# A change to a kernel

A Trainium2 kernel in Tile for eight cores. Each change is traced through the code before it is run; then its result is given, and at the end why.

## The inputs

From the reference program:

~~~python
D_MODEL = 2048
BATCH = 1
SEQ = 256
DEPTH = 2
HEAD_DIM = 64
N_Q_HEADS = 16
N_KV_HEADS = 4
Q_PER_KV = N_Q_HEADS // N_KV_HEADS
ATTN_WIDTH = N_Q_HEADS * HEAD_DIM
KV_WIDTH = N_KV_HEADS * HEAD_DIM
WINDOW = 128
BLOCK = 128
ROPE_THETA = 10000.0
SGU_GROUPS = 8
SGU_GROUP_DIM = 128
SGU_WIDTH = SGU_GROUPS * SGU_GROUP_DIM
CHUNK = 128
N_BRANCHES = 2
D_FF = ((-(-8 * D_MODEL // 3) + 255) // 256) * 256
IN_WIDTH = ATTN_WIDTH + 2 * KV_WIDTH + 2 * SGU_WIDTH + N_BRANCHES * D_MODEL
EPS = 1e-6
kernel_name = "hybrid_gated_swa_sgu_block"
_drawn_inputs = setup_float32
def setup_float32(seed: int = 0) -> dict:
    key = jax.random.key(0)
    ks = jax.random.split(key, 17)
    D = D_MODEL
    def nrm(k, shape, scale):
        return jax.random.normal(k, shape, jnp.float32) * scale
    return {
        "x": nrm(ks[0], (BATCH, SEQ, D), 1.0),
        "mix_norm": 1.0 + nrm(ks[1], (DEPTH, D), 0.02),
        "w_in": nrm(ks[2], (DEPTH, D, IN_WIDTH), D ** -0.5),
        "q_norm": 1.0 + nrm(ks[3], (DEPTH, HEAD_DIM), 0.02),
        "k_norm": 1.0 + nrm(ks[4], (DEPTH, HEAD_DIM), 0.02),
        "sinks": nrm(ks[5], (DEPTH, N_Q_HEADS), 0.5),
        "sgu_ln_g": 1.0 + nrm(ks[6], (DEPTH, SGU_WIDTH), 0.02),
        "sgu_ln_b": nrm(ks[7], (DEPTH, SGU_WIDTH), 0.02),
        "w_spatial": nrm(ks[8], (DEPTH, SGU_GROUPS, CHUNK, CHUNK), 0.5 * CHUNK ** -0.5),
        "b_spatial": 1.0 + nrm(ks[9], (DEPTH, SGU_GROUPS, CHUNK), 0.02),
        "w_attn_branch": nrm(ks[10], (DEPTH, ATTN_WIDTH, D), ATTN_WIDTH ** -0.5),
        "w_sgu_branch": nrm(ks[11], (DEPTH, SGU_WIDTH, D), SGU_WIDTH ** -0.5),
        "w_out": nrm(ks[12], (DEPTH, D, D), D ** -0.5),
        "ffn_norm": 1.0 + nrm(ks[13], (DEPTH, D), 0.02),
        "w_gate": nrm(ks[14], (DEPTH, D, D_FF), D ** -0.5),
        "w_up": nrm(ks[15], (DEPTH, D, D_FF), D ** -0.5),
        "w_down": nrm(ks[16], (DEPTH, D_FF, D), D_FF ** -0.5),
    }
def setup_float32(seed=0):
    import zlib
    import numpy as np
    out = dict(_drawn_inputs(seed))
    spreads = {}
    factors = {'mix_norm': 4.044,
     'q_norm': 8.0,
     'k_norm': 8.0,
     'sinks': 197.044,
     'sgu_ln_g': 24.456,
     'sgu_ln_b': 24.146,
     'b_spatial': 5.525,
     'ffn_norm': 10.292}
    for name, (base, spread) in spreads.items():
        noise = np.random.default_rng([zlib.crc32(name.encode()), seed]).standard_normal(out[name].shape)
        drawn = base * np.exp(spread * noise) if base else spread * noise
        out[name] = __import__('jax').numpy.asarray(drawn.astype(out[name].dtype))
    for name, factor in factors.items():
        out[name] = (out[name] * factor).astype(out[name].dtype)
    return out
def setup_inputs():
    return {k: jnp.asarray(v).astype(jnp.bfloat16) for k, v in setup_float32(0).items()}
~~~

## The kernel

This version passes the check below. Parts that the changes do not touch are left out, as marked.

~~~python
import math
import re
import numpy as np
import ml_dtypes
import concourse.bass as bass
from concourse import mybir
A3 = ("core_a", "core_b", "hbm")
BF = mybir.dt.bfloat16
F32 = mybir.dt.float32
I32 = mybir.dt.int32
U16 = mybir.dt.uint16
ALU = mybir.AluOpType
AF = mybir.ActivationFunctionType
AX = mybir.AxisListType
EPS = 1e-6
ALL = [list(range(8))]
GELU_C = math.sqrt(0.044715)
GELU_K = math.sqrt(2.0 / math.pi)
FFCH = ((0, 384), (384, 320))
def input_shard_spec():
    return {
        "sgu_ln_g": (None, A3),
# ... lines 23 to 49 left out
def kernel(tc, ins, outs):
    nc = tc.nc
    out = outs[0]
    consts_d = nc.inline_tensor(_tables().view(np.uint16), name="c_tables")
    V, S, G, T = nc.vector, nc.scalar, nc.gpsimd, nc.tensor
    SYNC = mybir.DependencyInfo(mybir.DependencyClass.Sync, mybir.DependencyReason.DATA)
    with tc.sbuf_pool(name="wp", bufs=1) as wp, tc.sbuf_pool(name="cp", bufs=1) as cp, \
# ... lines 57 to 59 left out
        pid = nc.sync.partition_id()
# ... lines 61 to 63 left out
        def wload(o, i):
            d = nc.sync.dma_start(out=o, in_=i)
            shape = i.shape
            us = 2.0 * float(np.prod(shape)) / 333e3 * (2 if shape[-1] < 256 else 1)
            ahead = 0.0
            for e, t in reversed(chain):
                ahead += t
                if ahead >= pace[0]:
                    tc.add_manual_dep(d.ins, e.ins.name, SYNC, reason="pace")
                    break
            chain.append((d, us))
            return d
        mhalf = cp.tile([128, 3], F32, name="mhalf")
        G.memset(mhalf[:], -0.5)
        consts = cp.tile([128, 896], U16, name="consts")
        S.dma_start(out=consts[:, 0:128], in_=consts_d[:, 0:128])
        g0r = cp.tile([16, 128], BF, name="g0r")
        S.dma_start(out=g0r[:], in_=ins["mix_norm"][0, :].rearrange("(t p) -> t p", p=128))
        gcr = cp.tile([6, 128], BF, name="gcr")
        xt = []
        for h in range(2):
            t = xp.tile([128, 2048], BF, name=f"xt{h}")
            wload(t[:], ins["x"][0, 128 * h:128 * h + 128, :])
            xt.append(t)
        ident = consts[:, 0:128].bitcast(BF)
# ... lines 89 to 91 left out
        def bload(src, shape, name, q=G):
            n = int(np.prod(shape))
            t = cp.tile([128, n], BF, name=name)
            q.dma_start(out=t[:], in_=src.partition_broadcast(128))
            if len(shape) == 1:
                return t
            return [t[:, i * shape[1]:(i + 1) * shape[1]] for i in range(shape[0])]
        qw = bload(ins["q_norm"][:, :].flatten(), (2, 64), "qw")
        kw = bload(ins["k_norm"][:, :].flatten(), (2, 64), "kw")
        lg, lb, snk = [], [], []
        w_sp = cp.tile([128, 2, 128], BF, name="w_sp")
        bs = cp.tile([128, 2], BF, name="bs")
        def load_tables():
            nc.sync.dma_start(out=consts[:, 128:640], in_=consts_d[:, 128:640])
        def load_small():
            nc.sync.dma_start(out=consts[:, 640:896], in_=consts_d[:, 640:896])
            snk.extend(bload(ins["sinks"][:, :].flatten(), (2, 2), "snk", nc.sync))
            nc.sync.dma_start(out=w_sp[:], in_=ins["w_spatial"][:, 0].rearrange("l i j -> i l j"))
            lg.extend(bload(ins["sgu_ln_g"][:, :].flatten(), (2, 128), "lg", nc.sync))
            lb.extend(bload(ins["sgu_ln_b"][:, :].flatten(), (2, 128), "lb", nc.sync))
            nc.sync.dma_start(out=gcr[0:4, :], in_=ins["ffn_norm"][:, :].rearrange("l (t p) -> (l t) p", p=128))
            nc.sync.dma_start(out=gcr[4:6, :], in_=ins["mix_norm"][1, bass.ds(pid * 256, 256)].rearrange("(t p) -> t p", p=128))
            nc.sync.dma_start(out=bs[:], in_=ins["b_spatial"][:, 0, :].rearrange("l i -> i l"))
        wd5 = wp.tile([128, 2048], BF, name="wd_5")
        V.memset(wd5[64:128, :], 0.0)
        hTt = [sp.tile([128, 6, 128], BF, name=f"hT{h}") for h in range(2)]
        for h in range(2):
            V.memset(hTt[h][64:128, 5, :], 0.0)
        wsT = []
        W = {}
        def load_mix(l):
            wi = ins["w_in"][l].rearrange("(t p) c -> p t c", p=128)
            w1 = []
            for kh in range(2):
                t = wp.tile([128, 8, 512], BF, name=f"w1_{kh}")
                ks = slice(8 * kh, 8 * kh + 8)
                for q in range(2):
                    kq, kd = slice(8 * kh + 4 * q, 8 * kh + 4 * q + 4), slice(4 * q, 4 * q + 4)
                    wload(t[:, kd, 0:128], wi[:, kq, bass.ds(pid * 128, 128)])
                    wload(t[:, kd, 128:192], wi[:, kq, bass.ds((pid // 2) * 64 + 1024, 64)])
                    wload(t[:, kd, 192:256], wi[:, kq, bass.ds((pid // 2) * 64 + 1280, 64)])
                    wload(t[:, kd, 256:384], wi[:, kq, bass.ds(pid * 128 + 1536, 128)])
                    wload(t[:, kd, 384:512], wi[:, kq, bass.ds(pid * 128 + 2560, 128)])
                    if l == 0 and kh == 0 and q == 0:
                        load_tables()
                w1.append(t)
            if l == 0:
                load_small()
            wg = []
            for kh in range(2):
                t = wp.tile([128, 8, 512], BF, name=f"wg_{kh}")
                for q in range(4):
                    kq, kd = slice(8 * kh + 2 * q, 8 * kh + 2 * q + 2), slice(2 * q, 2 * q + 2)
                    wload(t[:, kd, 0:256], wi[:, kq, bass.ds(pid * 256 + 3584, 256)])
                    wload(t[:, kd, 256:512], wi[:, kq, bass.ds(pid * 256 + 5632, 256)])
                wg.append(t)
            wa = wp.tile([128, 8, 256], BF, name="wa")
            for q in range(3):
                ks = slice(3 * q, min(3 * q + 3, 8))
                wload(wa[:, ks], ins["w_attn_branch"][l].rearrange("(t p) c -> p t c", p=128)[:, ks])
            ws = wp.tile([128, 8, 256], BF, name="ws")
            for q in range(3):
                ks = slice(3 * q, min(3 * q + 3, 8))
                wload(ws[:, ks], ins["w_sgu_branch"][l].rearrange("(t p) c -> p t c", p=128)[:, ks])
            wo = []
            wov = ins["w_out"][l].rearrange("(t p) c -> p t c", p=128)
            for kh in range(2):
                t = wp.tile([128, 8, 256], BF, name=f"wo_{kh}")
                for q in range(3):
                    k0, k1 = 3 * q, min(3 * q + 3, 8)
                    wload(t[:, k0:k1], wov[:, 8 * kh + k0:8 * kh + k1, :])
                wo.append(t)
            W[l] = dict(w1=w1, wg=wg, wa=wa, ws=ws, wo=wo)
        def load_gu(l):
            wgt, wup = [], []
            gv = ins["w_gate"][l].rearrange("(t p) c -> p t c", p=128)
            uv = ins["w_up"][l].rearrange("(t p) c -> p t c", p=128)
            for q in range(4):
                t = wp.tile([128, 4, 704], BF, name=f"wgt_{q}")
                u = wp.tile([128, 4, 704], BF, name=f"wup_{q}")
                for z in range(4):
                    wload(t[:, z], gv[:, 4 * q + z, :])
                    wload(u[:, z], uv[:, 4 * q + z, :])
                wgt.append(t)
                wup.append(u)
            W[l].update(wgt=wgt, wup=wup)
        def load_down(l):
            wd = [wp.tile([128, 2048], BF, name=f"wd_{q}") for q in range(5)] + [wd5]
            for z in range(2):
                for q in range(6):
                    n = 128 if q < 5 else 64
                    zs = slice(1024 * z, 1024 * z + 1024)
                    wload(wd[q][0:n, zs], ins["w_down"][l, 128 * q:128 * q + n, zs])
            W[l].update(wd=wd)
        def rms(ssq, tag):
            m = sp.tile([128, 1], F32, name="m_" + tag)
            G.tensor_scalar(m[:], ssq, 1.0 / 2048.0, EPS, ALU.mult, ALU.add)
            r = sp.tile([128, 1], F32, name="r_" + tag)
            G.tensor_tensor(r[:], m[:], mhalf[:, 0:1], ALU.pow)
            return m, r
        e1s = [xp.tile([128, 2, 128], BF, name=f"e1s{h}") for h in range(2)]
        e1d = [xp.tile([128, 8, 2, 128], BF, name=f"e1d{h}") for h in range(2)]
        e2s = [xp.tile([128, 2, 128], BF, name=f"e2s{h}") for h in range(2)]
        e2d = [xp.tile([128, 8, 2, 128], BF, name=f"e2d{h}") for h in range(2)]
        e3s = [xp.tile([128, 264], BF, name=f"e3s{h}") for h in range(2)]
        e3d = [xp.tile([128, 8, 264], BF, name=f"e3d{h}") for h in range(2)]
        e4s = xt
        e4d = e1d
        e5s = [xp.tile([128, 264], BF, name=f"e5s{h}") for h in range(2)]
        e5d = [xp.tile([128, 8, 264], BF, name=f"e5d{h}") for h in range(2)]
        shared = [t[:].bitcast(U16) if t.shape[-1] == 264 else t[:] for d in (e1d, e2d, e3d, e5d) for t in d]
        with tc.collective(replica_groups=ALL, shared_outs=shared, sems=21) as cc:
            sems = list(cc.sems)
            for h in range(2):
                G.memset(e3s[h][:], 0.0)
                G.memset(e5s[h][:], 0.0)
            g0p = pt.tile([128, 16], BF, name="ptr")
            T.transpose(g0p[:], g0r[:], ident[0:16, 0:16])
            g0 = cp.tile([128, 16], F32, name="g0")
            V.tensor_copy(g0[:], g0p[:])
# ... lines 212 to 217 left out
            for h in range(2):
                for q in range(4):
                    p = pt.tile([128, 4, 128], BF, name="ptr")
# ... lines 221 to 231 left out
                ssq = sp.tile([128, 1], F32, name=f"ssq0{h}")
                S.activation(sq, xt[h][:], AF.Square, accum_out=ssq[:])
                mr0.append(rms(ssq[:], f"x{h}"))
                t = xp.tile([128, 256], F32, name=f"xown{h}")
# ... lines 236 to 238 left out
            gcol = cp.tile([128, 6], F32, name="gcol")
            tril = cp.tile([128, 128], BF, name="tril")
            bsft = cp.tile([128, 2], F32, name="bsft")
            def small_consts(l):
                if l == 0:
                    G.tensor_copy(bsft[:], bs[:])
                t = cp.tile([128, 2], F32, name=f"nsnk{l}")
                G.tensor_scalar(t[:], snk[l], -1.0, None, ALU.mult)
                nsnk.append(t)
                bsf.append(bsft[:, l:l + 1])
            def rope_tables(l):
                cl, sl = [], []
                for h in range(2):
                    ct = cp.tile([128, 3, 64], F32, name=f"ct{h}")
                    st = cp.tile([128, 3, 64], F32, name=f"st{h}")
                    for j0, n, w in ((0, 2, qw[l]), (2, 1, kw[l])):
                        bc = lambda a: a.unsqueeze(1).broadcast_to([128, n, a.shape[-1]])
                        G.tensor_tensor(ct[:, j0:j0 + n, :], bc(rope[:, h, 0:64]), bc(w), ALU.mult)
                        G.tensor_tensor(st[:, j0:j0 + n, 0:32], bc(rope[:, h, 64:96]), bc(w[:, 32:64]), ALU.mult)
                        G.tensor_tensor(st[:, j0:j0 + n, 32:64], bc(rope[:, h, 96:128]), bc(w[:, 0:32]), ALU.mult)
                    cl.append(ct)
                    sl.append(st)
                CT.append(cl)
                ST.append(sl)
            def spatial_mask(l):
                wm = sp.tile([128, 128], BF, name="wspm")
                if l == 0:
                    G.tensor_scalar(tril[:], mask_a, -1.0, None, ALU.is_ge)
                G.tensor_tensor(wm[:], w_sp[:, l, :], tril[:], ALU.mult)
                return wm
            def spatial(l, wm):
                p = pt.tile([128, 128], BF, name="ptr")
                T.transpose(p[:], wm[:], ident)
                t = cp.tile([128, 128], BF, name=f"wsT{l}")
                S.activation(t[:], p[:], AF.Copy)
                wsT.append(t)
            def exchange(dst, src, h, **kw):
                recv = sems.pop(0)
                inc = cc.remote_dma_broadcast_einops(dst, src, remote_sem=recv, **kw)
                cc.wait_inc(recv, inc, acquire=[dst])
            def norm_columns():
                p = pt.tile([128, 6], BF, name="ptr")
                T.transpose(p[:], gcr[:], ident[0:6, 0:6])
                V.tensor_copy(gcol[:], p[:])
            def x_ready(h, j0, es, ed, add):
                xg = sp.tile([128, 256], BF, name=f"xgn{h}")
                V.tensor_tensor(xg[:], x_own[h][:], add, ALU.add)
                sq = sp.tile([128, 256], BF, name="sqn")
# ... lines 287 to 289 left out
                p = pt.tile([128, 2, 128], BF, name="ptr")
                for j in range(2):
                    T.transpose(p[:, j, :], xg[:, 128 * j:128 * j + 128], ident)
                V.tensor_tensor(es[h][:, 0:256].rearrange("p (a b) -> p a b", a=2), p[:],
                                gcol[:, j0:j0 + 2].unsqueeze(2).broadcast_to([128, 2, 128]), ALU.mult)
                exchange(ed[h][:].bitcast(U16), es[h][:].bitcast(U16), h, repeat="R p f -> S p R f")
            def norm_stat(ed, h, tag):
                s = sp.tile([128, 1], F32, name="ss_" + tag)
                v = ed[h][:, :, 256:258].bitcast(F32).rearrange("p a b -> p (a b)")
                V.tensor_reduce(s[:], v, AX.X, ALU.add)
                return rms(s[:], tag)
            st = {}
            def xk(h, k):
                return e5d[h][:, k // 2, 128 * (k % 2):128 * (k % 2) + 128]
            def s1(l, h):
                w = W[l]["w1"]
                p = pb.tile([128, 512], F32, name="pbig")
                d = st[l, h] = dict(p=p)
                for k in range(16):
                    T.matmul(p[:], lhsT=xk(h, k), rhs=w[k // 8][:, k % 8, :], start=k == 0, stop=k == 15)
                    if k % 4 == 3:
                        yield
                    if k == 7:
                        m, r = mr0[h] if l == 0 else norm_stat(e5d, h, f"a{h}")
                        d["r"] = r
                        sq = d["sq"] = sp.tile([128, 3, 65], F32, name=f"sqk{h}")
                        G.tensor_scalar(sq[:, :, 64], m[:].broadcast_to([128, 3]), 64.0 * EPS, None, ALU.mult)
                        d["rc"] = sp.tile([128, 1], F32, name=f"rc{h}")
                        G.tensor_scalar(d["rc"][:], r[:], GELU_C, None, ALU.mult)
                        d["hr"] = sp.tile([128, 1], F32, name=f"hr{h}")
                        G.tensor_scalar(d["hr"][:], r[:], 0.5, None, ALU.mult)
            def mixer(l, h):
                d = st[l, h]
                p, r, sq = d["p"], d["r"], d["sq"]
                ct, sn = CT[l][h], ST[l][h]
                nb = 1 + h
                nk = 128 * nb
                S.activation(sq[:, :, 0:64], p[:, 0:192].rearrange("p (a b) -> p a b", a=3), AF.Square)
                ss = sp.tile([128, 3], F32, name=f"ssk{h}")
                V.tensor_reduce(ss[:], sq[:], AX.X, ALU.add)
                rs = sp.tile([128, 3], F32, name=f"rs{h}")
                G.tensor_tensor(rs[:, 2:3], ss[:, 2:3], mhalf[:, 0:1], ALU.pow)
                G.tensor_tensor(rs[:, 0:2], ss[:, 0:2], mhalf[:, 0:2], ALU.pow)
                rp = sp.tile([128, 2], F32, name=f"rp{h}")
                G.tensor_scalar(rp[:], rs[:, 0:2], 0.125, None, ALU.mult)
                rn = sp.tile([128, 2], F32, name=f"rn{h}")
                G.tensor_scalar(rn[:], rs[:, 0:2], -0.125, None, ALU.mult)
                pq = p[:, 0:192].rearrange("p (a b) -> p a b", a=3)
                qa = sp.tile([128, 3, 64], F32, name=f"qa{h}")
                V.tensor_tensor(qa[:], pq, ct[:], ALU.mult)
                qb = sp.tile([128, 3, 64], F32, name=f"qb{h}")
                V.tensor_tensor(qb[:, :, 0:32], pq[:, :, 32:64], sn[:, :, 0:32], ALU.mult)
                V.tensor_tensor(qb[:, :, 32:64], pq[:, :, 0:32], sn[:, :, 32:64], ALU.mult)
                yield
                V.tensor_tensor(qa[:, 2, :], qa[:, 2, :], qb[:, 2, :], ALU.add)
                qr = sp.tile([128, 3, 64], BF, name=f"qr{h}")
                V.tensor_tensor(qr[:, 0:2, :], qa[:, 0:2, :], qb[:, 0:2, :], ALU.add)
                yield
                c2 = sp.tile([128, 256], F32, name=f"c2{h}")
                S.activation(qr[:, 2, :], qa[:, 2, :], AF.Copy, scale=rs[:, 2:3])
                S.activation(c2[:], p[:, 256:512], AF.Square, scale=d["rc"][:])
                yield
                z = sp.tile([128, 256], F32, name=f"z{h}")
                S.activation(z[:], p[:, 256:512], AF.Copy, scale=r[:])
                v = sp.tile([128, 64], BF, name=f"vt{h}")
                S.activation(v[:], p[:, 192:256], AF.Copy, scale=r[:])
                d["v"] = v
                yield
                tp = pt.tile([128, 3, 128], BF, name="ptr")
                for j in range(3):
                    T.transpose(tp[0:64, j, :], qr[:, j, :], ident)
                qk = sp.tile([64, 3, 128], BF, name=f"qkT{h}")
                V.tensor_copy(qk[:], tp[0:64])
                d["qk"] = qk
                sc = pt.tile([128, 2, nk], F32, name="ptr")
                T.matmul(sc[:], lhsT=ident, rhs=(mask_a, mask_b)[h].unsqueeze(1).broadcast_to([128, 2, nk]),
                         start=True, stop=False, skip_group_check=True)
                yield
                V.scalar_tensor_tensor(c2[:], c2[:], 1.0, z[:], ALU.add, ALU.mult)
                S.activation(c2[:], c2[:], AF.Tanh, scale=GELU_K)
                yield
                for hd in range(2):
                    for b in range(nb):
                        T.matmul(sc[:, hd, 128 * b:128 * b + 128], lhsT=qk[:, hd, :],
                                 rhs=st[l, h - nb + 1 + b]["qk"][:, 2, :],
                                 start=False, stop=True, skip_group_check=True)
                mx = sp.tile([128, 2], F32, name=f"mx{h}")
                V.tensor_reduce(mx[:], sc[:], AX.X, ALU.max)
                nm = sp.tile([128, 2], F32, name=f"nm{h}")
                V.tensor_tensor(nm[:], mx[:], rn[:], ALU.mult)
                yield
                V.tensor_tensor(nm[:], nm[:], nsnk[l][:], ALU.min)
                pr = sp.tile([128, 2, nk], BF, name=f"pr{h}")
                den = sp.tile([128, 2], F32, name=f"den{h}")
                es = sp.tile([128, 2], F32, name=f"es{h}")
                for hd in range(2):
                    S.activation(pr[:, hd, :], sc[:, hd, :], AF.Exp, bias=nm[:, hd:hd + 1], scale=rp[:, hd:hd + 1],
                                 accum_out=den[:, hd:hd + 1])
                V.tensor_tensor(es[:], nm[:], nsnk[l][:], ALU.subtract)
                S.activation(es[:], es[:], AF.Exp)
                gl = sp.tile([128, 256], F32, name=f"gl{h}")
                V.scalar_tensor_tensor(gl[:, 128:256], c2[:, 128:256], 1.0, z[:, 128:256], ALU.add, ALU.mult)
                bn = sp.tile([128, 6], F32, name=f"bn{h}")
                V.bn_stats(bn[:], gl[:, 128:256])
                mv = sp.tile([128, 2], F32, name=f"mv{h}")
                V.bn_aggr(mv[:], bn[:])
                lr = sp.tile([128, 1], F32, name=f"lr{h}")
                G.tensor_scalar(lr[:], mv[:, 1:2], 4.0 * EPS, None, ALU.add)
                G.tensor_tensor(lr[:], lr[:], mhalf[:, 0:1], ALU.pow)
                vc = gl[:, 128:256]
                V.scalar_tensor_tensor(vc, gl[:, 128:256], mv[:, 0:1], lg[l], ALU.subtract, ALU.mult)
                yield
                V.tensor_tensor(den[:], den[:], es[:], ALU.add)
                V.reciprocal(den[:], den[:])
                for hd in range(2):
                    V.tensor_scalar(pr[:, hd, :], pr[:, hd, :], den[:, hd:hd + 1], None, ALU.mult)
                yield
                vn = sp.tile([128, 128], BF, name=f"vn{h}")
                V.scalar_tensor_tensor(vn[:], vc, lr[:], lb[l], ALU.mult, ALU.add)
                sps = pt.tile([128, 128], F32, name="ptr")
                T.matmul(sps[:], lhsT=wsT[l][:], rhs=vn[:], start=True, stop=True)
                V.scalar_tensor_tensor(gl[:, 0:128], c2[:, 0:128], 1.0, z[:, 0:128], ALU.add, ALU.mult)
                yield
                tp = pt.tile([128, 2, nk], BF, name="ptr")
                for hd in range(2):
                    for b in range(nb):
                        T.transpose(tp[:, hd, 128 * b:128 * b + 128], pr[:, hd, 128 * b:128 * b + 128], ident)
                pT = sp.tile([128, 2, nk], BF, name=f"pT{h}")
                V.tensor_copy(pT[:], tp[:])
                yield
                so = sp.tile([128, 128], BF, name=f"so{h}")
                V.scalar_tensor_tensor(so[:], sps[:], bsf[l], gl[:, 0:128], ALU.add, ALU.mult)
                op = pt.tile([128, 128], F32, name="ptr")
                for hd in range(2):
                    for b in range(nb):
                        T.matmul(op[64 * hd:64 * hd + 64, :], lhsT=st[l, h - nb + 1 + b]["v"][:],
                                 rhs=pT[:, hd, 128 * b:128 * b + 128], start=b == 0, stop=b == nb - 1)
                tq = pt.tile([128, 128], BF, name="ptr")
                T.transpose(tq[:], so[:], ident)
                V.tensor_copy(e1s[h][:, 0, :], op[:])
                S.activation(e1s[h][:, 1, :], tq[:], AF.Copy, scale=0.5)
                exchange(e1d[h][:], e1s[h][:], h, repeat="R p a f -> S p R a f")
            def gates(l, h):
                w = W[l]["wg"]
                p = pb.tile([128, 512], F32, name="pbig")
                for k in range(16):
                    T.matmul(p[:], lhsT=xk(h, k), rhs=w[k // 8][:, k % 8, :], start=k == 0, stop=k == 15)
                    if k % 2 == 1 and k < 15:
                        yield
                t = sp.tile([128, 512], F32, name=f"tg{h}")
                S.activation(t[:], p[:], AF.Tanh, scale=st[l, h]["hr"][:])
                st[l, h]["tg"] = t
            def s2(l, h):
                w, tg = W[l], st[l, h]["tg"]
                mg = sp.tile([128, 2, 256], BF, name=f"mg{h}")
                for j in range(2):
                    p = pt.tile([128, 256], F32, name="ptr")
# ... lines 447 to 453 left out
                tp = pt.tile([128, 2, 128], F32, name="ptr")
# ... lines 455 to 459 left out
            def s3(l, h):
                w = W[l]
                p = pt.tile([128, 256], F32, name="ptr")
                for k in range(16):
                    T.matmul(p[:], lhsT=e2d[h][:, k // 2, k % 2, :], rhs=w["wo"][k // 8][:, k % 8, :],
                             start=k == 0, stop=k == 15)
                yield
                yield from x_ready(h, 2 * l, e3s, e3d, p[:])
            def s4(l, h):
# ... lines 469 to 471 left out
                def flip(i):
                    c0, n = FFCH[i]
                    k0, nf = c0 // 128, n // 128
                    hb = hbs[i]
                    tp = pt.tile([128, 3, 128], BF, name="ptr")
                    for j in range(nf):
                        T.transpose(tp[:, j, :], hb[:, 128 * j:128 * j + 128], ident)
                    if n % 128:
                        T.transpose(tp[0:64, nf, :], hb[:, 128 * nf:128 * nf + 64], ident)
                    S.activation(t6[:, k0:k0 + nf, :], tp[:, 0:nf, :], AF.Copy)
                    if n % 128:
                        V.tensor_copy(t6[0:64, k0 + nf, :], tp[0:64, nf, :])
                order = ((0, 0, 12), (1, 0, 12), (0, 12, 16), (1, 12, 16)) if l == h == 0 else ((0, 0, 16), (1, 0, 16))
                ps = {}
                for i, k0, k1 in order:
                    c0, n = FFCH[i]
                    if i not in ps:
                        ps[i] = [pt.tile([128, n], F32, name="ptr") if (l, h, i) == (0, 1, 0) else pb.tile([128, n], F32, name="pbig")
                                 for _ in range(2)]
                    for k in range(k0, k1):
# ... lines 492 to 494 left out
                        if i == 0 and k == 7:
                            _, r = norm_stat(e3d, h, f"f{h}")
                            hr = sp.tile([128, 1], F32, name=f"fr{h}")
                            G.tensor_scalar(hr[:], r[:], 0.5, None, ALU.mult)
                            hr2 = sp.tile([128, 1], F32, name=f"fr2{h}")
                            G.tensor_tensor(hr2[:], hr[:], r[:], ALU.mult)
                        if i == 1 and k == (13 if l == h == 0 else 11):
                            flip(0)
                        if k % 2 == 1 and k < 15:
                            yield
                    if k1 == 16:
                        t = sq2.tile([128, 384], F32, name="fft")[:, 0:n]
                        S.activation(t, ps[i][0][:], AF.Tanh, scale=hr[:])
                        V.scalar_tensor_tensor(t, t, 1.0, ps[i][0][:], ALU.add, ALU.mult)
                        hb = sq2.tile([128, n], BF, name=f"ffh{h}{c0}")
                        V.scalar_tensor_tensor(hb[:], t, hr2[:], ps[i][1][:], ALU.mult, ALU.mult)
                        hbs.append(hb)
                        yield
                flip(1)
                st[l, h]["hT"] = t6
            def s5(l, h):
                w, hT = W[l], hTt[h]
                last = l == 1 and h == 1
                for c in range(4):
                    p = pb.tile([128, 512], F32, name="pbig")
                    for k in range(6):
                        rhs = w["wd"][k][:, 512 * c:512 * c + 512]
                        if last:
                            rhs = w["wd"][k][:].rearrange("p (s z f) -> p z s f", s=8, z=2)[:, c // 2, 4 * (c % 2):4 * (c % 2) + 4]
                        T.matmul(p[:], lhsT=hT[:, k, :], rhs=rhs, start=k == 0, stop=k == 5)
                        if k == 2:
                            yield
                    if c % 2 or (l == 0 and h == 1):
                        S.activation(e4s[h][:, 512 * c:512 * c + 512], p[:], AF.Copy)
                    else:
                        V.tensor_copy(e4s[h][:, 512 * c:512 * c + 512], p[:])
                    if last and c % 2:
                        z = c // 2
                        exchange(e4d[h][:].rearrange("p r a f -> p a r f")[:, z], e4s[h][:, 1024 * z:1024 * z + 1024].rearrange("p (s c) -> p s c", s=8), h,
                                 rearrange="R p S c -> S p R c")
                    if c < 3:
                        yield
                if not last:
                    exchange(e4d[h][:].rearrange("p r a f -> p r (a f)"), e4s[h][:].rearrange("p (s c) -> p s c", s=8), h,
                             rearrange="R p S c -> S p R c")
            def s6(l, h):
                if l == 1 and h == 0:
                    p = sp.tile([128, 256], F32, name="c20")
                    V.tensor_reduce(p[:], e4d[h][:].rearrange("p r a f -> p (a f) r"), AX.X, ALU.add)
                elif l == 1:
                    p = pt.tile([128, 256], F32, name="ptr")
# ... lines 546 to 550 left out
                else:
                    p = pt.tile([128, 256], F32, name="ptr")
                    for k in range(8):
                        T.matmul(p[:], lhsT=ident, rhs=e4d[h][:, k].rearrange("p a f -> p (a f)"), start=k == 0, stop=k == 7)
                if l == 0:
                    yield
                    yield from x_ready(h, 4, e5s, e5d, p[:])
                else:
                    o = e2s[h]
                    V.tensor_tensor(o[:].rearrange("p a b -> p (a b)"), x_own[h][:], p[:], ALU.add)
                    exchange(e2d[h][:], o[:], h, repeat="R p a f -> S p R a f")
                    nc.sync.dma_start(out=out[0, 128 * h:128 * h + 128, :],
                                      in_=e2d[h][:].rearrange("p r a f -> p (r a f)"))
                yield
            rope_tables(0)
            kinds = dict(S1=s1, MX=mixer, G=gates, S2=s2, S3=s3, S4=s4, S5=s5, S6=s6)
            live = {}
            def warm(n):
                p = pb.tile([128, 512], F32, name="pbig")
                for _ in range(n):
                    T.matmul(p[:], lhsT=ident, rhs=xt[0][:, 0:512], start=True, stop=True)
            def go(plan):
                for tok in plan.split():
                    if tok[0] == "D":
                        warm(int(tok[1:]))
                        continue
                    kind, l, h, n = re.fullmatch(r"(S\d|MX|G)([01])([AB])(\d*)", tok).groups()
                    key = kind, int(l), "AB".index(h)
                    if key not in live:
                        live[key] = kinds[kind](*key[1:])
                    for _ in range(int(n) if n else 99):
                        if next(live[key], "end") == "end":
                            break
            E = mybir.EngineType
            with tc.manual_schedule(engines={E.PE, E.DVE, E.Activation, E.Pool}):
                go("S10A1 S10B1 S10A1 S10B1 S10A1 S10B1 S10A MX0A2")
                wm = spatial_mask(0)
                small_consts(0)
                go("S10B MX0B1 MX0A2 D3 MX0A1 MX0B1 MX0A1")
                spatial(0, wm)
                small_consts(1)
                go("D2 MX0A2 MX0B1 G0A4 MX0B2 MX0A3 G0A1 MX0A MX0B2 G0A2 MX0B1 G0A MX0B1 S20A1 MX0B1 S20A1 MX0B1 S20A MX0B G0B")
                norm_columns()
                rope_tables(1)
                go("S30A2 S20B1 S30A S20B1 S20B")
                pace[0] = 2.4
                load_mix(1)
                go("S40A4 S30B2 S40A2 S30B S40A7 S40B1 S40A1 S40B2 S40A2 S40B3 S40A S50A S40B5")
                wm = spatial_mask(1)
                go("S60A2 S40B2 S60A S40B3")
                pace[0] = 2.4
                load_gu(1)
                go("S50B1 S11A2 S40B S11A MX1A2")
                spatial(1, wm)
                go("MX1A2 S50B1 G1A1 MX1A2 S50B1 MX1A2 S50B2 MX1A1 S50B1 MX1A2 G1A1 MX1A S50B")
                pace[0] = 1.9
                load_down(1)
                go("G1A S21A2 S60B1 S21A S60B1 S60B D6 S31A2 S11B1 S31A S11B")
                go("MX1B4 S41A2 G1B1 MX1B2 S41A1 MX1B1 MX1B1 S41A3 MX1B1 MX1B1 MX1B1 S41A1 MX1B S41A1 G1B S21B2 S41A1 S21B S41A7"
                   " S31B2 S41A S51A1 S31B S51A5 S41B16 S51A S41B S51B4 S61A S51B S61B")
~~~

## The check

Each version is built for the chip and then run in the instruction-level simulator with its race detector on. The run must end, and the outputs must be finite and agree with the reference within bounds. A version can fail by a data race, a semaphore race, a deadlock, NaN or inf, wrong values, a read of memory that it has not written, or a refusal by the build. The simulator fills memory that was never written with NaN and refuses most reads of bytes that still belong to an earlier tile. Tile gives a tile its slot at its first write; tiles of one tag take their slots in the order in which the code first writes them, while other ready work may be reordered; a deadlock over slots is found when the kernel is built. The race detector takes semaphore waits and drains, with what follows from them, as order. Queue order serves between TensorE's matmuls and transposes, except in the row-tile case below; on another engine it does not order a compute instruction's write after an earlier compute instruction's read, whatever the distance. It also counts as data races, when nothing orders them, two engines on one PSUM bank and 32-partition quadrant, reads included; two matmuls from different row tiles of one tiling mode into one bank and quadrant; and two Pool instructions in which different Q7 cores both read or both write the same 16 partitions, the cores being counted from each operand's start partition. A wait on an engine's compute instruction covers its earlier compute instructions. Most reads of SBUF or PSUM bytes last written under another tensor's name are refused, padding included.

## Change 1, to the kernel above

~~~diff
--- before.py
+++ after.py
@@ -104,7 +104,6 @@
         def load_tables():
             nc.sync.dma_start(out=consts[:, 128:640], in_=consts_d[:, 128:640])
         def load_small():
-            nc.sync.dma_start(out=consts[:, 640:896], in_=consts_d[:, 640:896])
             snk.extend(bload(ins["sinks"][:, :].flatten(), (2, 2), "snk", nc.sync))
             nc.sync.dma_start(out=w_sp[:], in_=ins["w_spatial"][:, 0].rearrange("l i j -> i l j"))
             lg.extend(bload(ins["sgu_ln_g"][:, :].flatten(), (2, 128), "lg", nc.sync))
@@ -121,22 +120,19 @@
         W = {}
         def load_mix(l):
             wi = ins["w_in"][l].rearrange("(t p) c -> p t c", p=128)
-            w1 = []
-            for kh in range(2):
-                t = wp.tile([128, 8, 512], BF, name=f"w1_{kh}")
-                ks = slice(8 * kh, 8 * kh + 8)
-                for q in range(2):
-                    kq, kd = slice(8 * kh + 4 * q, 8 * kh + 4 * q + 4), slice(4 * q, 4 * q + 4)
-                    wload(t[:, kd, 0:128], wi[:, kq, bass.ds(pid * 128, 128)])
-                    wload(t[:, kd, 128:192], wi[:, kq, bass.ds((pid // 2) * 64 + 1024, 64)])
-                    wload(t[:, kd, 192:256], wi[:, kq, bass.ds((pid // 2) * 64 + 1280, 64)])
-                    wload(t[:, kd, 256:384], wi[:, kq, bass.ds(pid * 128 + 1536, 128)])
-                    wload(t[:, kd, 384:512], wi[:, kq, bass.ds(pid * 128 + 2560, 128)])
-                    if l == 0 and kh == 0 and q == 0:
+            w1 = [wp.tile([128, 8, 512], BF, name=f"w1_{kh}") for kh in range(2)]
+            qkv = ((0, 128, pid * 128), (128, 64, (pid // 2) * 64 + 1024), (192, 64, (pid // 2) * 64 + 1280))
+            uv = ((256, 128, pid * 128 + 1536), (384, 128, pid * 128 + 2560))
+            for part in (qkv, uv):
+                for q in range(4):
+                    for c, n, src in part:
+                        wload(w1[q // 2][:, 4 * (q % 2):4 * (q % 2) + 4, c:c + n], wi[:, 4 * q:4 * q + 4, bass.ds(src, n)])
+                    if l == 0 and part is qkv and q == 0:
                         load_tables()
-                w1.append(t)
-            if l == 0:
-                load_small()
+                    if l == 0 and part is uv and q == 0:
+                        load_small()
+                if l == 0 and part is qkv:
+                    nc.sync.dma_start(out=consts[:, 640:896], in_=consts_d[:, 640:896])
             wg = []
             for kh in range(2):
                 t = wp.tile([128, 8, 512], BF, name=f"wg_{kh}")
@@ -200,7 +196,7 @@
         e5s = [xp.tile([128, 264], BF, name=f"e5s{h}") for h in range(2)]
         e5d = [xp.tile([128, 8, 264], BF, name=f"e5d{h}") for h in range(2)]
         shared = [t[:].bitcast(U16) if t.shape[-1] == 264 else t[:] for d in (e1d, e2d, e3d, e5d) for t in d]
-        with tc.collective(replica_groups=ALL, shared_outs=shared, sems=21) as cc:
+        with tc.collective(replica_groups=ALL, shared_outs=shared, sems=25) as cc:
             sems = list(cc.sems)
             for h in range(2):
                 G.memset(e3s[h][:], 0.0)
@@ -303,10 +299,10 @@
                 return e5d[h][:, k // 2, 128 * (k % 2):128 * (k % 2) + 128]
             def s1(l, h):
                 w = W[l]["w1"]
-                p = pb.tile([128, 512], F32, name="pbig")
+                p = pb.tile([128, 256], F32, name="pbig")
                 d = st[l, h] = dict(p=p)
                 for k in range(16):
-                    T.matmul(p[:], lhsT=xk(h, k), rhs=w[k // 8][:, k % 8, :], start=k == 0, stop=k == 15)
+                    T.matmul(p[:], lhsT=xk(h, k), rhs=w[k // 8][:, k % 8, 0:256], start=k == 0, stop=k == 15)
                     if k % 4 == 3:
                         yield
                     if k == 7:
@@ -318,7 +314,50 @@
                         G.tensor_scalar(d["rc"][:], r[:], GELU_C, None, ALU.mult)
                         d["hr"] = sp.tile([128, 1], F32, name=f"hr{h}")
                         G.tensor_scalar(d["hr"][:], r[:], 0.5, None, ALU.mult)
-            def mixer(l, h):
+            def s1z(l, h):
+                w = W[l]["w1"]
+                p = pb.tile([128, 256], F32, name="pbig")
+                st[l, h]["pz"] = p
+                for k in range(16):
+                    T.matmul(p[:], lhsT=xk(h, k), rhs=w[k // 8][:, k % 8, 256:512], start=k == 0, stop=k == 15)
+                    if k % 4 == 3:
+                        yield
+            def sgu(l, h):
+                d = st[l, h]
+                p, r = d["pz"], d["r"]
+                c2 = sp.tile([128, 256], F32, name=f"c2{h}")
+                S.activation(c2[:], p[:], AF.Square, scale=d["rc"][:])
+                z = sp.tile([128, 256], F32, name=f"z{h}")
+                S.activation(z[:], p[:], AF.Copy, scale=r[:])
+                yield
+                V.scalar_tensor_tensor(c2[:], c2[:], 1.0, z[:], ALU.add, ALU.mult)
+                S.activation(c2[:], c2[:], AF.Tanh, scale=GELU_K)
+                yield
+                gl = sp.tile([128, 256], F32, name=f"gl{h}")
+                V.scalar_tensor_tensor(gl[:, 128:256], c2[:, 128:256], 1.0, z[:, 128:256], ALU.add, ALU.mult)
+                bn = sp.tile([128, 6], F32, name=f"bn{h}")
+                V.bn_stats(bn[:], gl[:, 128:256])
+                mv = sp.tile([128, 2], F32, name=f"mv{h}")
+                V.bn_aggr(mv[:], bn[:])
+                lr = sp.tile([128, 1], F32, name=f"lr{h}")
+                G.tensor_scalar(lr[:], mv[:, 1:2], 4.0 * EPS, None, ALU.add)
+                G.tensor_tensor(lr[:], lr[:], mhalf[:, 0:1], ALU.pow)
+                vc = gl[:, 128:256]
+                V.scalar_tensor_tensor(vc, gl[:, 128:256], mv[:, 0:1], lg[l], ALU.subtract, ALU.mult)
+                V.scalar_tensor_tensor(gl[:, 0:128], c2[:, 0:128], 1.0, z[:, 0:128], ALU.add, ALU.mult)
+                yield
+                vn = sp.tile([128, 128], BF, name=f"vn{h}")
+                V.scalar_tensor_tensor(vn[:], vc, lr[:], lb[l], ALU.mult, ALU.add)
+                sps = pt.tile([128, 128], F32, name="ptr")
+                T.matmul(sps[:], lhsT=wsT[l][:], rhs=vn[:], start=True, stop=True)
+                yield
+                so = sp.tile([128, 128], BF, name=f"so{h}")
+                V.scalar_tensor_tensor(so[:], sps[:], bsf[l], gl[:, 0:128], ALU.add, ALU.mult)
+                tq = pt.tile([128, 128], BF, name="ptr")
+                T.transpose(tq[:], so[:], ident)
+                S.activation(e1s[h][:, 1, :], tq[:], AF.Copy, scale=0.5)
+                exchange(e1d[h][:, :, 1, :], e1s[h][:, 1, :], h, repeat="R p f -> S p R f")
+            def attn(l, h):
                 d = st[l, h]
                 p, r, sq = d["p"], d["r"], d["sq"]
                 ct, sn = CT[l][h], ST[l][h]
@@ -345,12 +384,8 @@
                 qr = sp.tile([128, 3, 64], BF, name=f"qr{h}")
                 V.tensor_tensor(qr[:, 0:2, :], qa[:, 0:2, :], qb[:, 0:2, :], ALU.add)
                 yield
-                c2 = sp.tile([128, 256], F32, name=f"c2{h}")
                 S.activation(qr[:, 2, :], qa[:, 2, :], AF.Copy, scale=rs[:, 2:3])
-                S.activation(c2[:], p[:, 256:512], AF.Square, scale=d["rc"][:])
-                yield
-                z = sp.tile([128, 256], F32, name=f"z{h}")
-                S.activation(z[:], p[:, 256:512], AF.Copy, scale=r[:])
+                yield
                 v = sp.tile([128, 64], BF, name=f"vt{h}")
                 S.activation(v[:], p[:, 192:256], AF.Copy, scale=r[:])
                 d["v"] = v
@@ -365,9 +400,6 @@
                 T.matmul(sc[:], lhsT=ident, rhs=(mask_a, mask_b)[h].unsqueeze(1).broadcast_to([128, 2, nk]),
                          start=True, stop=False, skip_group_check=True)
                 yield
-                V.scalar_tensor_tensor(c2[:], c2[:], 1.0, z[:], ALU.add, ALU.mult)
-                S.activation(c2[:], c2[:], AF.Tanh, scale=GELU_K)
-                yield
                 for hd in range(2):
                     for b in range(nb):
                         T.matmul(sc[:, hd, 128 * b:128 * b + 128], lhsT=qk[:, hd, :],
@@ -387,28 +419,11 @@
                                  accum_out=den[:, hd:hd + 1])
                 V.tensor_tensor(es[:], nm[:], nsnk[l][:], ALU.subtract)
                 S.activation(es[:], es[:], AF.Exp)
-                gl = sp.tile([128, 256], F32, name=f"gl{h}")
-                V.scalar_tensor_tensor(gl[:, 128:256], c2[:, 128:256], 1.0, z[:, 128:256], ALU.add, ALU.mult)
-                bn = sp.tile([128, 6], F32, name=f"bn{h}")
-                V.bn_stats(bn[:], gl[:, 128:256])
-                mv = sp.tile([128, 2], F32, name=f"mv{h}")
-                V.bn_aggr(mv[:], bn[:])
-                lr = sp.tile([128, 1], F32, name=f"lr{h}")
-                G.tensor_scalar(lr[:], mv[:, 1:2], 4.0 * EPS, None, ALU.add)
-                G.tensor_tensor(lr[:], lr[:], mhalf[:, 0:1], ALU.pow)
-                vc = gl[:, 128:256]
-                V.scalar_tensor_tensor(vc, gl[:, 128:256], mv[:, 0:1], lg[l], ALU.subtract, ALU.mult)
                 yield
                 V.tensor_tensor(den[:], den[:], es[:], ALU.add)
                 V.reciprocal(den[:], den[:])
                 for hd in range(2):
                     V.tensor_scalar(pr[:, hd, :], pr[:, hd, :], den[:, hd:hd + 1], None, ALU.mult)
-                yield
-                vn = sp.tile([128, 128], BF, name=f"vn{h}")
-                V.scalar_tensor_tensor(vn[:], vc, lr[:], lb[l], ALU.mult, ALU.add)
-                sps = pt.tile([128, 128], F32, name="ptr")
-                T.matmul(sps[:], lhsT=wsT[l][:], rhs=vn[:], start=True, stop=True)
-                V.scalar_tensor_tensor(gl[:, 0:128], c2[:, 0:128], 1.0, z[:, 0:128], ALU.add, ALU.mult)
                 yield
                 tp = pt.tile([128, 2, nk], BF, name="ptr")
                 for hd in range(2):
@@ -417,18 +432,13 @@
                 pT = sp.tile([128, 2, nk], BF, name=f"pT{h}")
                 V.tensor_copy(pT[:], tp[:])
                 yield
-                so = sp.tile([128, 128], BF, name=f"so{h}")
-                V.scalar_tensor_tensor(so[:], sps[:], bsf[l], gl[:, 0:128], ALU.add, ALU.mult)
                 op = pt.tile([128, 128], F32, name="ptr")
                 for hd in range(2):
                     for b in range(nb):
                         T.matmul(op[64 * hd:64 * hd + 64, :], lhsT=st[l, h - nb + 1 + b]["v"][:],
                                  rhs=pT[:, hd, 128 * b:128 * b + 128], start=b == 0, stop=b == nb - 1)
-                tq = pt.tile([128, 128], BF, name="ptr")
-                T.transpose(tq[:], so[:], ident)
                 V.tensor_copy(e1s[h][:, 0, :], op[:])
-                S.activation(e1s[h][:, 1, :], tq[:], AF.Copy, scale=0.5)
-                exchange(e1d[h][:], e1s[h][:], h, repeat="R p a f -> S p R a f")
+                exchange(e1d[h][:, :, 0, :], e1s[h][:, 0, :], h, repeat="R p f -> S p R f")
             def gates(l, h):
                 w = W[l]["wg"]
                 p = pb.tile([128, 512], F32, name="pbig")
@@ -481,7 +491,8 @@
                     S.activation(t6[:, k0:k0 + nf, :], tp[:, 0:nf, :], AF.Copy)
                     if n % 128:
                         V.tensor_copy(t6[0:64, k0 + nf, :], tp[0:64, nf, :])
-                order = ((0, 0, 12), (1, 0, 12), (0, 12, 16), (1, 12, 16)) if l == h == 0 else ((0, 0, 16), (1, 0, 16))
+                outer = l == h == 0
+                order = [(i, k, k + 2) for k in range(0, 16, 2) for i in range(2)] if outer else [(0, 0, 16), (1, 0, 16)]
                 ps = {}
                 for i, k0, k1 in order:
                     c0, n = FFCH[i]
@@ -498,7 +509,7 @@
                             G.tensor_scalar(hr[:], r[:], 0.5, None, ALU.mult)
                             hr2 = sp.tile([128, 1], F32, name=f"fr2{h}")
                             G.tensor_tensor(hr2[:], hr[:], r[:], ALU.mult)
-                        if i == 1 and k == (13 if l == h == 0 else 11):
+                        if i == 1 and k == 11 and not outer:
                             flip(0)
                         if k % 2 == 1 and k < 15:
                             yield
@@ -563,10 +574,10 @@
                                       in_=e2d[h][:].rearrange("p r a f -> p (r a f)"))
                 yield
             rope_tables(0)
-            kinds = dict(S1=s1, MX=mixer, G=gates, S2=s2, S3=s3, S4=s4, S5=s5, S6=s6)
+            kinds = dict(S1=s1, SZ=s1z, AT=attn, SG=sgu, G=gates, S2=s2, S3=s3, S4=s4, S5=s5, S6=s6)
             live = {}
             def warm(n):
-                p = pb.tile([128, 512], F32, name="pbig")
+                p = pt.tile([128, 512], F32, name="ptr")
                 for _ in range(n):
                     T.matmul(p[:], lhsT=ident, rhs=xt[0][:, 0:512], start=True, stop=True)
             def go(plan):
@@ -574,7 +585,7 @@
                     if tok[0] == "D":
                         warm(int(tok[1:]))
                         continue
-                    kind, l, h, n = re.fullmatch(r"(S\d|MX|G)([01])([AB])(\d*)", tok).groups()
+                    kind, l, h, n = re.fullmatch(r"(S\d|SZ|AT|SG|G)([01])([AB])(\d*)", tok).groups()
                     key = kind, int(l), "AB".index(h)
                     if key not in live:
                         live[key] = kinds[kind](*key[1:])
@@ -583,28 +594,29 @@
                             break
             E = mybir.EngineType
             with tc.manual_schedule(engines={E.PE, E.DVE, E.Activation, E.Pool}):
-                go("S10A1 S10B1 S10A1 S10B1 S10A1 S10B1 S10A MX0A2")
+                go("S10A1 S10B1 S10A1 S10B1 S10A1 S10B1 S10A AT0A2 S10B")
                 wm = spatial_mask(0)
                 small_consts(0)
-                go("S10B MX0B1 MX0A2 D3 MX0A1 MX0B1 MX0A1")
+                go("AT0B1 SZ0A1 SZ0B1 AT0A2 AT0B1 AT0A1 SZ0A1 SZ0B1 AT0B2 AT0A1 AT0B1")
                 spatial(0, wm)
                 small_consts(1)
-                go("D2 MX0A2 MX0B1 G0A4 MX0B2 MX0A3 G0A1 MX0A MX0B2 G0A2 MX0B1 G0A MX0B1 S20A1 MX0B1 S20A1 MX0B1 S20A MX0B G0B")
                 norm_columns()
+                go("AT0A1 AT0B1 SZ0A1 SZ0B1 AT0A1 AT0B1 SZ0A SG0A1 AT0A1 SZ0B SG0B1 AT0B1 AT0A SG0A1 AT0B1 SG0A1 AT0B SG0B1 G0A3"
+                   " SG0A1 SG0B1 G0A1 SG0A G0A1 SG0B1 G0A1 SG0B G0A G0B2 S20A1 G0B4 S20A1 S20A G0B S20B2 S20B")
                 rope_tables(1)
-                go("S30A2 S20B1 S30A S20B1 S20B")
+                go("S30A2 D4 S30A S30B1 S40A2 S30B1 S30B S40A4 S40B2 S40A2 S40B2 S40A2 S40B1 S40A2 S40B1 S40A2 S40B1 S40A2")
                 pace[0] = 2.4
                 load_mix(1)
-                go("S40A4 S30B2 S40A2 S30B S40A7 S40B1 S40A1 S40B2 S40A2 S40B3 S40A S50A S40B5")
+                go("S40B4 S40A S50A S40B5")
                 wm = spatial_mask(1)
                 go("S60A2 S40B2 S60A S40B3")
                 pace[0] = 2.4
                 load_gu(1)
-                go("S50B1 S11A2 S40B S11A MX1A2")
+                go("S50B1 S11A2 S40B S11A AT1A2")
                 spatial(1, wm)
-                go("MX1A2 S50B1 G1A1 MX1A2 S50B1 MX1A2 S50B2 MX1A1 S50B1 MX1A2 G1A1 MX1A S50B")
+                go("SZ1A2 AT1A2 SZ1A1 AT1A1 SZ1A SG1A1 AT1A1 S50B1 SG1A1 AT1A1 S50B1 SG1A1 AT1A1 S50B1 AT1A1 SG1A1 S50B1 AT1A SG1A S50B")
                 pace[0] = 1.9
                 load_down(1)
-                go("G1A S21A2 S60B1 S21A S60B1 S60B D6 S31A2 S11B1 S31A S11B")
-                go("MX1B4 S41A2 G1B1 MX1B2 S41A1 MX1B1 MX1B1 S41A3 MX1B1 MX1B1 MX1B1 S41A1 MX1B S41A1 G1B S21B2 S41A1 S21B S41A7"
-                   " S31B2 S41A S51A1 S31B S51A5 S41B16 S51A S41B S51B4 S61A S51B S61B")
+                go("G1A S21A2 S60B1 S21A S60B1 S60B D6 S31A2 S11B1 S31A S11B AT1B2 SZ1B2 AT1B2 SZ1B1 AT1B1 SZ1B SG1B1 AT1B1 S41A1 SG1B1"
+                   " AT1B1 S41A1 SG1B1 AT1B1 S41A1 AT1B1 SG1B1 S41A1 AT1B SG1B G1B S41A2 S21B2 S41A1 S21B S41A7 S31B2 S41A S51A1 S31B S51A5"
+                   " S41B16 S51A S41B S51B4 S61A S51B S61B")
~~~

### Trace

1. Hunks in the diff's order.
 - load_small drops `consts[:, 640:896]`; load_mix loads w1 in two column parts and issues that consts load after the qkv part.
 - `sems=21` becomes 25.
 - s1 makes a 256-column pbig; the new s1z makes another 256-column pbig; mixer is split into attn and sgu, which send `e1d[h][:, :, 0, :]` and `[:, :, 1, :]`.
 - s4 gets `outer`, a list of two-k steps as `order`, and a narrowed flip(0) condition.
 - kinds and the regex change, warm moves from pb/"pbig" to pt/"ptr", and the plan strings are rewritten.

2. Does the load split leave a hole? For q = 0..3, `w1[q // 2][:, 4 * (q % 2):4 * (q % 2) + 4, c:c + n]` covers tile 0 rows 0-3, 4-7, then tile 1 rows 0-3, 4-7. The columns are 0-127, 128-191, 192-255, then 256-383, 384-511. That is all 512 columns of all 8 rows of both tiles. `consts[:, 640:896]` is still written once for l = 0, and load_small once at uv, q = 0. Complete.

3. Does the semaphore count fit? Each exchange pops one. Before: e1 4, e2 from s2 4, e3 4, e4 3 + 2 = 5, e5 2, final e2 2, which is 21. With e1 sent in halves there are four more, 25. This equals `sems=25`.

4. Are the half sends legal and ordered? The source is [128, 128] and the destination [128, 8, 128] under "R p f -> S p R f", the form x_ready already uses on e3d. The destination slices are disjoint, each with its own semaphore and `acquire=[dst]`. On reuse of e1d as e4d, a core sends e4 of layer 0 only after e2 and e3 arrived from all peers, which follow their s2 reads of e1d. The layer-1 halves follow e5, which every peer sends after its s6 read of e4d. sgu of layer 1 hangs on s1z, which reads e5d, so the chain holds for the earlier half too.

5. Are the new names written before use? `st[l, h]["pz"]` is set in s1z, and `r`, `rc` are set in s1 at k == 7. S10A and S10B finish before SZ0A opens, and SZ0A ends before SG0A1. wsT[0] comes from `spatial(0, wm)`, before SG0A reaches its matmul. lg, lb and bsf come from load_small and small_consts. attn B needs `st[l, 0]["qk"]` in its sixth segment; AT0A has run 2 + 2 + 1 segments by the time AT0B has run 4, and qk is made in A's fifth. In order.

6. Can pbig slots block? The pool line is left out, but the passing s4 for (0, 0) already held four pbig at once. Layer 0 now writes S1A, S1B, SZA, SZB, then G0A and G0B; S1A's last read is the `v` copy in attn, well before G0A3. Then S40A holds four. S40B's i = 1 pair must wait for two of these to be freed. S40A's trips before "S40B4" add up to 2+4+2+2+2+2+2 = 16. Its yields in the outer order are 7 per i for k = 1..13, that is 14, plus one after each `hbs.append(hb)`: 16. Both activation groups are therefore issued before S40B4 takes S40B from 7 to 11 yields and opens its i = 1 pair after its eighth. No cycle here. The warm tile on "ptr" has only TensorE writers, so it frees without another engine.

7. Does S40A still fill its transposed output? The old outer order was (0,0,12), (1,0,12), (0,12,16), (1,12,16), and flip(0) ran at i = 1, k = 13, when hbs[0] existed. The new order is (0,0,2), (1,0,2), ... (0,14,16), (1,14,16). At (1,12,14) hbs[0] does not exist yet, so the old place would not serve. The new line is:
 `if i == 1 and k == 11 and not outer:` / `flip(0)`.
 For l = h = 0, `outer` is True and the condition is false on every trip: first (0, 0), middle (1, 11), last (1, 15).

8. Is flip(0) called elsewhere for that pass? The last trip (i = 1, k1 = 16) makes hb, appends it and yields. After the loop stands only `flip(1)`, then `st[l, h]["hT"] = t6`. The hunk offsets on both sides of this place are +11 (498 to 509, 563 to 574), so the diff added nothing between. The lines left out at the head of s4 precede flip's definition, and the ones in the k loop were there when line 13/11 supplied the call. flip(0) never runs for (0, 0).

9. Which bytes does it leave? `FFCH[0]` is (0, 384), so flip(0) would write `t6[:, 0:3, :]`. flip(1) has c0 = 384, n = 320: k0 = 3, nf = 2, so it writes blocks 3 and 4 and `t6[0:64, 5, :]`. The setup memset covers only `hTt[h][64:128, 5, :]`. t6's binding is among the lines left out, but s5 takes `hT = hTt[h]` and hTt has no other visible writer, so t6 is that tile. Blocks 0, 1 and 2 of hTt[0] have no writer before layer 0's s5.

10. Who reads them? The plan issues "S40A S50A". s5 runs `T.matmul(p[:], lhsT=hT[:, k, :], ...)` for k = 0..5; k = 0, c = 0 already reads hTt[0][:, 0, :]. No layer-1 write can come first: S41A is far later and depends through e4, s6 and e5 on this result. The memory was never written and holds NaN in the simulator. Without a refusal the NaN would go into every column of p, e4s and the exchange.

11. Remaining places, briefly. S40B is not outer, so flip(0) at k = 11 remains; its 7 + 4 + 5 trips make 16 and the next token runs flip(1) before S50B1. Layer 1's SZ1A is opened after S11A, and SG1A reads pz after SZ1A ends. The 256-column matmuls stay inside one bank, and attn and sgu use no engine on PSUM that the old mixer did not.

12. Weighing: the loads, semaphore count, half sends and slot order all close. The missing flip(0) is certain on every schedule, and it surfaces at the first matmul of S50A as a read of an unwritten 128-column block. Classed by its cause, this is an unwritten read; NaN spreading onward is the second possible label. A build-time slot cycle is the smaller risk, with the pool line unseen. The forecast is failure at that read.

Verdict before the run: it reads memory that it has not written, or goes out of bounds (chance of passing: 3 in 100).

### Result

The version read memory that it had not written, or went out of bounds.

~~~text
concourse.bass_interp.WorkerFailure: Worker process crashed during simulation: 1 (exit code 1), 2 (exit code 1), 3 (exit code 1), 4 (exit code 1), 5 (exit code 1), 6 (exit code 1), 7 (exit code 1), 8 (exit code 1)
Worker 1 raised RuntimeError: Attempt to read data for sbuf tensor hT0_138 (id: 17) accessed memory that's uninitialized
(The other workers' errors are in this exception's `raised`, and on stderr.)
~~~

## Trying a fix

Steps 7 to 10 already found it: the message's `hT0_138` is `hTt[0]`, whose blocks 0 to 2 `flip(0)` never fills when `outer` is true. The repair must call it after `hbs[0]` exists; beside `flip(1)` both entries exist and the S40B "ptr" pair has had its last read issued.

~~~diff
--- before.py
+++ after.py
@@ -522,4 +522,6 @@
                         hbs.append(hb)
                         yield
+                if outer:
+                    flip(0)
                 flip(1)
                 st[l, h]["hT"] = t6
~~~

With both flips in the last resumption of S40A, blocks 0 to 4 and the lower half of block 5 are written before S50A reads them; the memset supplies the rest. The two outputs of `FFCH` keep separate tags. The new risk is one more "ptr" tile, but its readers need nothing issued later, so a slot cycle is unlikely. A fault hidden after layer 0's first s5, in the half sends or layer 1, is the larger remaining risk. Chance of passing: 88 in 100.

The patched version passed the check.

The pass confirms that the missing `flip(0)` was the fault, and the check found no second one behind it; on a chip the patched version was not run. The patch cures it and keeps the alternating two-k order. The first flip moves behind both accumulations. A call at i = 1, k = 15 would also come after `hbs[0]` is made; that place was not tried.

## Why change 1 failed

The check decides by its rule that memory must be written before it is read. Before the change, `flip(0)` ran at i = 1, k = 13, inside the piece (1, 12, 16), after (0, 12, 16) had appended `hbs[0]`.

A chip would be harmed too: by the code, the matmul multiplies whatever those SBUF bytes hold into every column of `p`, so layer 0's down projection of that row half is wrong (not run).

The trace in hindsight. The forecast was right. Steps 7 to 10 decided it, and the patched version's pass bears them out.

Step 8's count holds: both hunk headers give +11 (498 to 509, 563 to 574), and the hunk at 498 keeps its length, so nothing was added between.

Step 9 binds `t6` to `hTt[h]` by inference, its line being left out; the named tensor and the pass support it. Step 12's remaining doubt about a slot cycle is settled: the failing version reached simulation, and the patched version, with one more "ptr" tile, ran to the end.

To carry over. When a loop's order changes and a call inside it is made conditional, check that in each excluded case the bytes that the call fills are still written before they are read, by that call elsewhere or by another write.
